# A change to a kernel

A Trainium2 kernel in Tile for eight cores. Each change is traced through the code before it is run; then its result is given, and at the end why.

## The inputs

From the reference program:

~~~python
D_MODEL = 1024
BATCH = 1
SEQ = 1024
DEPTH = 2
HEAD_DIM = 64
N_GROUPS = 4
GROUP_WIDTH = D_MODEL // N_GROUPS
N_GROUP_HEADS = GROUP_WIDTH // HEAD_DIM
N_IN_SLICES = 13
D_IN = N_IN_SLICES * GROUP_WIDTH
D_FF = 4 * D_MODEL
CONV_WIDTH = 4
RG_LRU_C = 8.0
RET_CHUNK = 128
HGRN_CHUNK = 64
SB_BLOCK = 128
ROPE_BASE = 10000.0
LN_EPS = 1e-5
NORM_EPS = 1e-6
GATE_FLOOR = 1e-30
DEEPNORM_ALPHA = (2 * DEPTH) ** 0.25
DEEPNORM_BETA = (8 * DEPTH) ** -0.25
kernel_name = "hybrid_rglru_retention_stickbreak_hgrn2"
_drawn_inputs = setup_float32
def setup_float32(seed: int = 0) -> dict:
    key = jax.random.key(0)
    ks = jax.random.split(key, 24)
    f32 = jnp.float32
    nrm = lambda k, shape, s: jax.random.normal(k, shape, f32) * s
    lam_u = jax.random.uniform(ks[10], (DEPTH, GROUP_WIDTH), f32, minval=0.9, maxval=0.999)
    lam_p = lam_u ** (1.0 / RG_LRU_C)
    return {
        "x": jax.random.normal(ks[0], (BATCH, SEQ, D_MODEL), f32),
        "ln_in_g": 1.0 + nrm(ks[1], (D_MODEL,), 0.02),
        "ln_in_b": nrm(ks[2], (D_MODEL,), 0.02),
        "w_in": nrm(ks[3], (DEPTH, D_MODEL, D_IN), D_MODEL ** -0.5),
        "conv_w": nrm(ks[4], (DEPTH, CONV_WIDTH, GROUP_WIDTH), CONV_WIDTH ** -0.5),
        "conv_b": nrm(ks[5], (DEPTH, GROUP_WIDTH), 0.02),
        "rg_wa": nrm(ks[6], (DEPTH, N_GROUP_HEADS, HEAD_DIM, HEAD_DIM), HEAD_DIM ** -0.5),
        "rg_ba": nrm(ks[7], (DEPTH, N_GROUP_HEADS, HEAD_DIM), 0.1),
        "rg_wx": nrm(ks[8], (DEPTH, N_GROUP_HEADS, HEAD_DIM, HEAD_DIM), HEAD_DIM ** -0.5),
        "rg_bx": nrm(ks[9], (DEPTH, N_GROUP_HEADS, HEAD_DIM), 0.1),
        "rg_lambda": jnp.log(lam_p) - jnp.log1p(-lam_p),
        "ret_norm_g": 1.0 + nrm(ks[11], (DEPTH, GROUP_WIDTH), 0.02),
        "hgrn_lb_logits": nrm(ks[12], (DEPTH, GROUP_WIDTH), 0.5),
        "hgrn_norm_g": 1.0 + nrm(ks[13], (DEPTH, GROUP_WIDTH), 0.02),
        "w_out": nrm(ks[14], (DEPTH, D_MODEL, D_MODEL), D_MODEL ** -0.5 * DEEPNORM_BETA),
        "ln1_g": 1.0 + nrm(ks[15], (DEPTH, D_MODEL), 0.02),
        "ln1_b": nrm(ks[16], (DEPTH, D_MODEL), 0.02),
        "w_up": nrm(ks[17], (DEPTH, D_MODEL, D_FF), D_MODEL ** -0.5),
        "w_down": nrm(ks[18], (DEPTH, D_FF, D_MODEL), D_FF ** -0.5 * DEEPNORM_BETA),
        "ln2_g": 1.0 + nrm(ks[19], (DEPTH, D_MODEL), 0.02),
        "ln2_b": nrm(ks[20], (DEPTH, D_MODEL), 0.02),
    }
def setup_float32(seed=0):
    import zlib
    import numpy as np
    out = dict(_drawn_inputs(seed))
    spreads = {}
    factors = {'conv_b': 3.026, 'rg_ba': 8.0, 'rg_bx': 8.0, 'ret_norm_g': 8.0, 'hgrn_norm_g': 8.0}
    for name, (base, spread) in spreads.items():
        noise = np.random.default_rng([zlib.crc32(name.encode()), seed]).standard_normal(out[name].shape)
        drawn = base * np.exp(spread * noise) if base else spread * noise
        out[name] = __import__('jax').numpy.asarray(drawn.astype(out[name].dtype))
    for name, factor in factors.items():
        out[name] = (out[name] * factor).astype(out[name].dtype)
    return out
def setup_inputs():
    return {k: jnp.asarray(v).astype(jnp.bfloat16) for k, v in setup_float32(0).items()}
~~~

## The kernel

This version passes the check below. Parts that the changes do not touch are left out, as marked.

~~~python
import contextlib
import math
import ml_dtypes
import numpy as np
import concourse.bass as bass
from concourse import mybir
from concourse.libnrt import PhysicalAddress
from concourse.replica_groups import get_dma_mask_from_physical, get_hbm_peer, logical_to_physical_core_id
BF = mybir.dt.bfloat16
F32 = mybir.dt.float32
AF = mybir.ActivationFunctionType
OP = mybir.AluOpType
GROUPS = [list(range(8))]
ALPHA = 4.0 ** 0.25
NEG = -1e30
AX, AG_, RQ, RK, RV, RG, SQ, SK, SV, DQ, DF, DV, DG = range(13)
def input_shard_spec():
    return {"x": (None, ("core_a", "core_b", "hbm"), None), "w_up": (None, None, "hbm"), "w_down": (None, "hbm", None)}
def _constants():
    i = np.arange(128)
    ident = np.eye(128)
    tri = -(i[:, None] >= i[None, :]).astype(np.float64)
    negones = -np.ones((128, 128))
    same = (i[:, None] // 64 == i[None, :] // 64).astype(np.float64)
# ... lines 25 to 77 left out
NSLOT = 20
COLS = ((0, 512), (512, 256), (768, 256))
DEPTH_DMA = 3
KORD = (0, 1, 5, 2, 3, 6, 4, 7)
def kernel(tc, ins, outs):
    nc = tc.nc
    V, S, T, P = nc.vector, nc.scalar, nc.tensor, nc.gpsimd
# ... lines 85 to 92 left out
    with contextlib.ExitStack() as st:
# ... lines 94 to 98 left out
        def bank(dt=F32, n=512):
            return pp.tile([128, n], dt, tag="ps", name="ps")
        def bank2():
            return pp.tile([128, 2, 512], F32, tag="pb", name="pb", bufs=2)
        def t2(name, dt=BF, n=256):
            return ap.tile([128, n], dt, tag=name, name=name)
# ... lines 105 to 109 left out
        cb = cp.tile([128, 1344], BF, name="cb")
        pc = cp.tile([128, 316], F32, name="pc")
        cf = cp.tile([128, 768], F32, name="cf")
        identf = cp.tile([128, 128], F32, name="identf")
        rows = {}
        def src_of(l, kind, i):
            if kind == "in":
                return ins["w_in"][l, :, 256 * i : 256 * i + 256].rearrange("(k p) c -> p k c", p=128)
            if kind == "up":
                return ins["w_up"][l, :, 256 * i : 256 * i + 256].rearrange("(k p) c -> p k c", p=128)
            w = ins["w_out" if kind == "out" else "w_down"]
            return w[l, 256 * i : 256 * i + 256, :].rearrange("(k p) c -> p k c", p=128)
        units, dmas = {}, []
        state = {"next": 0, "live": 0}
        def bounded(d):
            if len(dmas) >= DEPTH_DMA:
                tc.add_manual_dep(
                    d.ins,
                    dmas[-DEPTH_DMA].ins.name,
                    mybir.DependencyInfo(mybir.DependencyClass.Sync, mybir.DependencyReason.DATA),
                    reason="bounded weight prefetch",
                )
            dmas.append(d)
        def pump():
            while state["next"] < len(stream):
                l, kind, i = stream[state["next"]]
                if kind in ("in", "up", "out", "down"):
# ... lines 137 to 140 left out
                    t_ = wp.tile(shape, BF, name="w", tag="w", bufs=NSLOT)
# ... lines 142 to 145 left out
                elif kind == "row":
                    t_ = cp.tile([128, 1024], BF, name=i + str(l), tag="lnv" + i[-1], bufs=2)
# ... lines 148 to 160 left out
        def done_unit():
            state["live"] -= 1
            pump()
        zrow = cp.tile([1, 512], BF, name="zrow")
        V.memset(zrow[:], 0.0)
        preld = cp.tile([128, 1], F32, name="preld")
        V.memset(preld[:], 0.0)
        S.activation(preld[:], preld[:], AF.Softplus)
        xt = ap.tile([128, 1024], BF, name="xt", tag="xt")
        nc.sync.dma_start(out=xt[:], in_=x[0, :, :])
        nc.sync.dma_start(out=cb[:, 0:128], in_=cb_d[:, 0:128])
        lnrow_in = cp.tile([16, 128], BF, name="lnrow_in")
        for q, nm in enumerate(("ln_in_g", "ln_in_b")):
            nc.scalar.dma_start(out=lnrow_in[8 * q : 8 * q + 8, :], in_=ins[nm][:].rearrange("(k p) -> k p", p=128))
        lnrow = cp.tile([64, 128], BF, name="lnrow")
        prow = cp.tile([44, 128], BF, name="prow")
        gw = {nm: cp.tile([128, 2, 2, 128], BF, name=nm) for nm in ("rg_wa", "rg_wx")}
        for nm in gw:
            P.memset(gw[nm][:], 0.0)
        def load_params():
            pr = lambda nm, pat, **kw: ins[nm].rearrange(pat, **kw)
            nc.scalar.dma_start(out=prow[0:16, :], in_=ins["conv_w"][:, :, :].rearrange("l t (j p) -> (l t j) p", p=128))
            nc.scalar.dma_start(out=prow[16:20, :], in_=ins["conv_b"][:, :].rearrange("l (j p) -> (l j) p", p=128))
            nc.scalar.dma_start(out=prow[20:24, :], in_=ins["rg_ba"][:, :, :].rearrange("l (j u) i -> (l j) (u i)", u=2))
            nc.scalar.dma_start(out=prow[24:28, :], in_=ins["rg_bx"][:, :, :].rearrange("l (j u) i -> (l j) (u i)", u=2))
            for q, nm in enumerate(("rg_lambda", "ret_norm_g", "hgrn_lb_logits", "hgrn_norm_g")):
                nc.scalar.dma_start(
                    out=prow[28 + 4 * q : 32 + 4 * q, :], in_=ins[nm][:, :].rearrange("l (j p) -> (l j) p", p=128)
                )
        load_params()
        def load_gates():
            for nm in gw:
                for u in range(2):
                    nc.gpsimd.dma_start(
                        out=gw[nm][64 * u : 64 * u + 64, :, :, 64 * u : 64 * u + 64],
                        in_=ins[nm][:, :, :, :].rearrange("l (j u) i o -> u i l j o", u=2)[u],
                    )
        def load_lnrows():
            for q, nm in enumerate(("ln1_g", "ln1_b", "ln2_g", "ln2_b")):
                nc.gpsimd.dma_start(
                    out=lnrow[16 * q : 16 * q + 16, :], in_=ins[nm][:, :].rearrange("l (k p) -> (l k) p", p=128)
                )
# ... lines 203 to 231 left out
        mhalf = cp.tile([128, 8], F32, name="mhalf")
        with tc.issue_after(pid_ins):
            V.memset(mhalf[:], -0.5)
        sufp = cp.tile([128, 2, 128], F32, name="sufp")
        V.memset(sufp[:, :, 127:128], 1.0)
        zeros = cp.tile([128, 128], F32, name="zeros")
        V.memset(zeros[:], 0.0)
        kvr = cp.tile([128, 8, 512], BF, name="kvr")
        cxr = cp.tile([128, 9, 6], BF, name="cxr")
        V.memset(cxr[:, 0, :], 0.0)
        h1p = cp.tile([128, 8, 128], BF, name="h1p")
        prt = cp.tile([128, 1024], BF, name="prt")
        sst32 = cp.tile([128, 130], F32, name="stt")
        rgs = cp.tile([128, 4], F32, name="rgs")
        fhx = cp.tile([128, 2, 2, 8], F32, name="fhx")
        V.memset(fhx[:], 0.0)
        addx = cp.tile([128, 2, 8], F32, name="addx")
        V.memset(addx[:], 0.0)
        V.memset(addx[:, :, 0:1], 1.0)
        ssts = [cp.tile([128, 2, 128], BF, name=f"sst{c_}") for c_ in range(2)]
        for t_ in ssts:
            P.memset(t_[:], 0.0)
        dwr = cp.tile([128, 8, 2, 128], BF, name="dwr")
        lncol = cp.tile([128, 80], F32, name="lncol")
        par = cp.tile([128, 44], F32, name="par")
        pcol = lambda base, l, j: par[:, base + 2 * l + j : base + 2 * l + j + 1]
        def lncols(nm, l, k):
            if nm == "ln_in":
                return lncol[:, k : k + 1], lncol[:, 8 + k : 9 + k]
            b_ = 16 if nm == "ln1" else 48
            return lncol[:, b_ + 8 * l + k : b_ + 8 * l + k + 1], lncol[:, b_ + 16 + 8 * l + k : b_ + 17 + 8 * l + k]
        def ln_stats(src, add=None):
            stt = sp.tile([128, 3, 6], F32, tag="bn", name="bn")
            for c, (c0, w_) in enumerate(COLS):
                if add is not None:
                    add(c, slice(c0, c0 + w_))
                V.bn_stats(stt[:, c, :], src[:, c0 : c0 + w_])
            mv = sp.tile([128, 2], F32, tag="mv", name="mv")
            lastmm["aggr"] = V.bn_aggr(mv[:], stt[:].rearrange("p a b -> p (a b)"))
            rs = sp.tile([128, 1], F32, tag="rs", name="rs")
            V.tensor_scalar_add(rs[:], mv[:, 1:2], 1e-5)
            lastmm["pow"] = P.tensor_tensor(rs[:], rs[:], mhalf[:, 0:1], OP.pow)
            return mv[:, 0:1], rs[:]
        def layer_norm(src, nm, l, add=None, pre=None, act=True):
# ... lines 276 to 278 left out
            n = ap.tile([128, 1024], BF, tag="ln_n", name="ln_n")
            hT = ap.tile([128, 8, 128], BF, tag="hT", name="hT")
            nmr = sp.tile([128, 1], F32, tag="nmr", name="nmr")
# ... lines 282 to 298 left out
            def residual():
                g, b = rows[nm + "_g", l], rows[nm + "_b", l]
                h = ap.tile([128, 1024], F32, tag="hres", name="hres")
                for c in range(2):
                    cs = slice(512 * c, 512 * c + 512)
                    with tc.issue_after(hT_ins.ins):
                        V.tensor_scalar(h[:, cs], src[:, cs], mean, rs, OP.subtract, OP.mult)
                    P.tensor_tensor(h[:, cs], h[:, cs], g[:, cs], OP.mult)
                    lastmm["hres"] = P.tensor_tensor(h[:, cs], h[:, cs], b[:, cs], OP.add)
                return h
            return hT, residual
        def rstd(o2, nm, after):
# ... lines 311 to 316 left out
            v4 = sp.tile([128, 4], F32, tag="v4" + nm, name="v4")
# ... lines 318 to 320 left out
            r4 = t2(nm, F32)
            def finish(after):
                with tc.issue_after(lastmm[after].ins):
                    lastmm["r4" + nm] = V.tensor_copy(
                        r4[:].rearrange("p (h e) -> p h e", h=4), v4[:].unsqueeze(2).to_broadcast([128, 4, 64])
                    )
                rps = bank2()[:, 0, :]
                for j in range(2):
                    T.transpose(rps[:, 128 * j : 128 * j + 128], r4[:, 128 * j : 128 * j + 128], identf[:])
                return rps
            return finish
        def open_bank():
            ps = bank()
            T.matmul(ps[:], lhsT=zrow[:, 0:128], rhs=zrow[:], start=True, stop=False)
            return ps
        lastmm = {}
        def keep_warm(n, rhs=None):
            ps = bank2()
            for q in range(n):
                if rhs is not None:
                    for c in range(4):
                        T.matmul(ps[:, q % 2, 128 * c : 128 * c + 128], lhsT=ident, rhs=rhs, start=True, stop=True)
                else:
                    T.matmul(ps[:, q % 2, :], lhsT=ident, rhs=cb[:, 0:512], start=True, stop=True)
        def last_trigger():
            return next(
                i for i in reversed(nc.cur_bb.bb.instructions)
                if isinstance(i, mybir.InstRemoteDMABroadcastHostgenTriggerAnt)
            )
        open_ps = {}
        def mixers(l, hT, residual):
            def half(s_, part):
                w = units[l, "in", s_]
                if part == 0:
                    open_ps[s_] = bank()
                ps = open_ps[s_]
                if s_ in (SV, DV, RV):
                    for k in range(4 * part, 4 * part + 4):
                        T.matmul(ps[:, 0:256], lhsT=hT[:, k, :], rhs=w[:, k, :], start=k == 0, stop=k == 7)
                else:
                    js = slice(128 * part, 128 * part + 128)
                    for k in range(8):
                        T.matmul(ps[:, js], lhsT=w[:, k, js], rhs=hT[:, k, :], start=k == 0, stop=k == 7)
                if part:
                    done_unit()
                return ps
            def proj(s_):
                half(s_, 0)
                return half(s_, 1)
            xa = ap.tile([128, 2, 132], BF, tag="xa", name="xa")
            cxs = ap.tile([128, 6], BF, tag="cxs", name="cxs")
            dcw = ap.tile([128, 8, 128], BF, tag="dcw", name="dcw")
            tf, f0, kr = t2("tf", F32), t2("f0", F32), t2("kr")
            kr0 = ap.tile([128, 256], BF, tag="x2t", name="kr0")
            dq, qf = t2("dq"), t2("qf")
            kvs = ap.tile([128, 512], BF, tag="kvs", name="kvs")
            sq, dv, rv = t2("sq"), t2("dv"), t2("rv")
            trig, hs = {}, {}
            def step_ax(ps):
                S.copy(xa[:, :, 3:131], j2(ps[:, 0:256]))
                if l == 0:
                    param_cols()
                V.tensor_copy(j2(cxs[:]), xa[:, :, 128:131])
                with tc.collective(replica_groups=GROUPS, shared_outs=[cxr[:]], sems=1, stream="cx") as cc:
                    inc = cc.remote_dma_broadcast_einops(
                        cxr[:, 1:9, :], cxs[:], remote_sem=cc.sems[0], repeat="R p f -> S p R f"
                    )
                    trig["cx"] = last_trigger()
                    cc.wait_inc(cc.sems[0], inc, acquire=[cxr[:]])
                hs["after"] = trig["cx"]
                with tc.issue_after(trig["cx"]):
                    P.tensor_tensor(
                        dcw[:],
# ... lines 394 to 397 left out
            def step_df(ps):
# ... lines 399 to 412 left out
                V.tensor_scalar_max(f0[:], f0[:], 1e-30)
                with tc.issue_after(hs["after"]):
                    P.tensor_copy(kr0[:], kr[:])
            stt = sst32[:, 0:128].bitcast(BF)
            sc = sst32[:, 128:130]
            amask = []
            amall = ap.tile([128, 8, 512], BF, tag="ffT", name="amall")
            segs = [f0]
            def halo():
                V.tensor_copy(
                    xa[:, :, 0:3], cxr[:, bass.ds(pid_v, 1), :].rearrange("p o (j t) -> p (o j) t", j=2)
                )
            def step_dq(ps):
                S.copy(dq[:], ps[:, 0:256])
                qf_ins = V.tensor_mul(qf[:], dq[:], f0[:])
                if l:
                    with tc.issue_after(qf_ins.ins):
                        halo()
                    products()
            def products():
                for lv in range(1, 8):
                    sv = segs[-1][:].rearrange("p (b w) -> p b w", w=2)
                    if lv < 7:
                        ns = ap.tile([128, 256 >> lv], F32, tag=f"seg{lv}", name=f"seg{lv}")
                        V.tensor_mul(ns[:], sv[:, :, 0], sv[:, :, 1])
                        segs.append(ns)
                    else:
                        V.tensor_mul(sc[:, 0:2], sv[:, :, 0], sv[:, :, 1])
            def later(v, lv):
                return v.rearrange("p (b w m) -> p b w m", w=2, m=1 << (lv - 1))[:, :, 1, :]
            def level(lv):
                sps = bank2()
                n = 64 if lv else 128
                for j in range(2):
                    for u in range(2):
                        us = slice(64 * u, 64 * u + 64)
                        js = slice(128 * j, 128 * j + 128)
                        T.matmul(
                            sps[:, u, n * j : n * j + n],
                            lhsT=kr[us, js],
                            rhs=later(qf[us, js], lv) if lv else dq[us, js],
                            start=True,
                            stop=True,
                        )
                if lv > 0:
                    m = 1 << (lv - 1)
                    nb = 128 // m
                    qv = qf[:].rearrange("p (b w m) -> p b w m", w=2, m=m)
                    kv = kr[:].rearrange("p (b w m) -> p b w m", w=2, m=m)
                    sv = segs[lv - 1][:].rearrange("p (b w) -> p b w", w=2)
                    bc = lambda v: v.unsqueeze(2).to_broadcast([128, nb, m])
                    V.tensor_mul(qv[:, :, 1, :], qv[:, :, 1, :], bc(sv[:, :, 0]))
                    hs["ins"] = V.tensor_mul(kv[:, :, 0, :], kv[:, :, 0, :], bc(sv[:, :, 1]))
                am = amall[:, lv, 0 : 4 * n]
                amv = am.rearrange("p (u j t) -> p u j t", u=2, j=2)
                msk = hmask[lv].unsqueeze(1).unsqueeze(1).to_broadcast([128, 2, 2, n])
                spv = sps[:, :, 0 : 2 * n]
                if lv % 2:
                    raw = sp.tile([128, 256], BF, tag="relu", name="hraw")
                    S.copy(raw[:].rearrange("p (u c) -> p u c", u=2), spv)
                    with tc.issue_after(hs["after"]):
                        P.tensor_tensor(amv, raw[:].rearrange("p (u j t) -> p u j t", u=2, j=2), msk, OP.mult)
                else:
                    V.tensor_mul(amv, spv.rearrange("p u (j t) -> p u j t", j=2), msk)
                amask.append(am)
            def rope1(s_, scale):
                ps = open_ps[s_]
                raw = ap.tile([128, 256], BF, tag="rraw", name="rraw", bufs=2)
                V.tensor_scalar_mul(raw[:], ps[:, 0:256], scale)
                c_ = t2("rcos", F32)
                with tc.issue_after(hs["after"]):
                    P.tensor_tensor(j2(c_[:]), j2(raw[:]), cosT.unsqueeze(1).to_broadcast([128, 2, 128]), OP.mult)
                return raw, c_
            def rope2(raw, c_, nm):
                pp_ = bank()
                T.matmul(pp_[:, 0:256], lhsT=perm, rhs=raw[:], start=True, stop=True)
                s2 = t2("rsin", F32)
                V.tensor_mul(j2(s2[:]), j2(pp_[:, 0:256]), sinT.unsqueeze(1).to_broadcast([128, 2, 128]))
                r_ = t2(nm)
                lastmm[nm] = V.tensor_add(r_[:], c_[:], s2[:])
                return r_
            def gate(s_, nm):
                ps = proj(s_)
                g_ = t2(nm)
                S.copy(g_[:], ps[:, 0:256])
                return g_
            def silu2(g_, nm):
                t_ = t2(nm)
                S.activation(t_[:], g_[:], AF.Tanh, scale=0.5)
                return t_
            def silu_mul(g_, t_, o, after, key):
                with tc.issue_after(lastmm[after].ins):
                    V.scalar_tensor_tensor(g_[:], t_[:], 1.0, g_[:], OP.add, OP.mult)
                    lastmm[key] = V.tensor_mul(g_[:], o[:, 0:256], g_[:])
            blks = [None, 6, 5, 4, 3, 2, 1, 0]
            lall = ap.tile([128, 4, 2, 2, 256], BF, tag="lall", name="lall")
# ... lines 509 to 530 left out
            def masked_act(dst, ps, q, fn):
                for kk in range(2):
                    kb = blks[2 * q + kk]
                    kw = {} if kb is None else {"bias": sbias[:, kb : kb + 1]}
                    ins_ = S.activation(dst[:, q, :, kk, :], ps[:, :, 256 * kk : 256 * kk + 256], fn, **kw)
                return ins_
            def stick_z(q):
                ps = bank2()
                zmm(ps, q, False)
                return masked_act(lall, ps, q, AF.Softplus)
            def step_k(ps):
                S.copy(kvs[:, 0:256], ps[:, 0:256])
            def step_v(ps):
                S.copy(kvs[:, 256:512], ps[:, 0:256])
            def exchange_kv():
                with tc.collective(replica_groups=GROUPS, shared_outs=[kvr[:]], sems=1, stream="kv") as cc:
                    inc = cc.remote_dma_broadcast_einops(
                        kvr[:], kvs[:], remote_sem=cc.sems[0], repeat="R p f -> S p R f"
                    )
                    trig["kv"] = last_trigger()
                    cc.wait_inc(cc.sems[0], inc, acquire=[kvr[:]])
                if l:
                    hs["after"] = trig["kv"]
            def build_dwr():
                S.copy(identf[:], ident)
                if True:
                    for c in range(2):
                        P.tensor_tensor(
                            dwr[:, :, c, :],
                            ident.unsqueeze(1).to_broadcast([128, 8, 128]),
                            wret[:, :, c : c + 1].to_broadcast([128, 8, 128]),
                            OP.mult,
                        )
# ... lines 564 to 566 left out
            def conv():
                ps = bank()
                for j in range(2):
                    for k in range(4):
# ... lines 571 to 581 left out
            def gate_mms():
                gps = bank()
                for j in range(2):
                    for q_, nm in enumerate(("rg_wa", "rg_wx")):
                        T.matmul(
                            gps[:, 256 * q_ + 128 * j : 256 * q_ + 128 * j + 128],
                            lhsT=gw[nm][:, l, j, :],
                            rhs=xc[:, 128 * j : 128 * j + 128],
                            start=True,
                            stop=True,
                        )
                return gps
            def rg_gates(gps, j):
                js = slice(128 * j, 128 * j + 128)
                q_ = 2 * l + j
                S.activation(tr[:, js], gps[:, js], AF.Tanh, scale=0.5, bias=hb[:, 2 * l + j : 2 * l + j + 1])
                S.activation(ta[:, js], tr[:, js], AF.Tanh, scale=ls4[:, 4 + q_ : 5 + q_], bias=ls4[:, 4 + q_ : 5 + q_])
                S.activation(a[:, js], tr[:, js], AF.Exp, scale=ls4[:, q_ : q_ + 1], bias=ls4[:, q_ : q_ + 1])
                S.activation(
                    ti[:, js], gps[:, 256 + 128 * j : 384 + 128 * j], AF.Tanh, scale=0.5,
                    bias=hb[:, 4 + 2 * l + j : 5 + 2 * l + j],
                )
            def step_q(ps):
                S.mul(sq[:], ps[:, 0:256], 0.125)
            def step_dv(ps):
                V.tensor_copy(dv[:], ps[:, 0:256])
            kend = ap.tile([128, 256], BF, tag="silu_t", name="kend")
            def suffix_keys():
                with after(hs["ins"].ins if l else None):
                    for j in range(2):
                        V.tensor_tensor_scan(
                            sufp[:, j, 126::-1], j2(f0[:])[:, j, 127:0:-1], zeros[:, 0:127], 1.0, OP.mult, OP.add
                        )
                    lastmm["kend"] = V.tensor_mul(j2(kend[:]), j2(kr0[:]), sufp[:])
            rkrow, krow = t2("rkrow"), t2("krow")
            def key_rows():
                ktp = bank(BF, 1024)
                for j in range(2):
                    T.transpose(ktp[:, 128 * j : 128 * j + 128], rk[:, 128 * j : 128 * j + 128], ident)
                    T.transpose(ktp[:, 256 + 128 * j : 384 + 128 * j], kend[:, 128 * j : 128 * j + 128], ident)
                V.tensor_mul(
                    rkrow[:].rearrange("p (h d) -> p h d", h=4),
                    ktp[:, 0:256].rearrange("p (h d) -> p h d", h=4),
                    kdec.unsqueeze(2).to_broadcast([128, 4, 64]),
                )
                V.tensor_copy(krow[:], ktp[:, 256:512])
            str32 = ap.tile([128, 8, 130], F32, tag="str", name="str")
            str_ = str32[:, :, 0:128].bitcast(BF)
            scr = str32[:, :, 128:130]
            def states():
                kvps = bank()
                for q_, (kk_, vv_) in enumerate(((rkrow, rv), (krow, dv))):
                    for h in range(4):
                        j, u = h // 2, h % 2
                        T.matmul(
                            kvps[64 * u : 64 * u + 64, 128 * q_ + 64 * j : 128 * q_ + 64 + 64 * j],
                            lhsT=kk_[:, 64 * h : 64 * h + 64],
                            rhs=vv_[:, 64 * h : 64 * h + 64],
                            start=True,
                            stop=True,
                        )
                V.tensor_copy(stt, kvps[:, 0:256])
                with tc.collective(replica_groups=GROUPS, shared_outs=[str32[:]], sems=1, stream="st") as cc:
                    inc = cc.remote_dma_broadcast_einops(
                        str32[:], sst32[:], remote_sem=cc.sems[0], repeat="R p f -> S p R f"
                    )
                    trig["st"] = last_trigger()
                    cc.wait_inc(cc.sems[0], inc, acquire=[str32[:]])
            lsuf = ap.tile([128, 4, 2, 2, 256], BF, tag="lsuf", name="lsuf")
            def suffix_logs():
                for q in range(1, 4):
                    prev = lall[:, 0, :, 0, :] if q == 1 else lsuf[:, q - 1, :, 1, :]
                    V.tensor_add(lsuf[:, q, :, 0, :], prev, lall[:, q - 1, :, 1, :])
                    V.tensor_add(lsuf[:, q, :, 1, :], lsuf[:, q, :, 0, :], lall[:, q, :, 0, :])
            wall = ap.tile([128, 4, 2, 2, 256], BF, tag="wall", name="wall")
            def phase2(q):
                ps = bank2()
                c0 = 256 if q == 0 else 0
                for u in range(2):
                    T.matmul(
                        ps[:, u, :], lhsT=tri, rhs=lall[:, q, u].rearrange("p k c -> p (k c)"),
                        start=True, stop=False,
                    )
                for u in range(2):
                    rhs = lall[:, 0, u, 0, :] if q == 0 else lsuf[:, q, u].rearrange("p k c -> p (k c)")
                    T.matmul(ps[:, u, c0:], lhsT=negones, rhs=rhs, start=False, stop=False)
                zmm(ps, q, True)
                masked_act(wall, ps, q, AF.Exp)
# ... lines 670 to 672 left out
            rgr = ap.tile([128, 8, 4], F32, tag="rgr", name="rgr")
            def after(ins_):
                return tc.issue_after(ins_) if l else contextlib.nullcontext()
            def newton(E):
                if E is P:
                    P.tensor_tensor(nt[:], yv[:], yv[:], OP.mult)
                    P.tensor_tensor(nt[:], nt[:], ny[:], OP.mult)
                    P.tensor_scalar(nt[:], nt[:], -0.5, 1.5, OP.mult, OP.add)
                    P.tensor_tensor(yv[:], nt[:], yv[:], OP.mult)
                else:
                    V.tensor_mul(nt[:], yv[:], yv[:])
                    V.scalar_tensor_tensor(nt[:], ny[:], -0.5, nt[:], OP.mult, OP.mult)
                    return V.scalar_tensor_tensor(yv[:], nt[:], 1.5, yv[:], OP.add, OP.mult).ins
            def rg_newton():
                nonlocal ny, yv, nt
                yv, ny, nt = t2("tf", F32), t2("f0", F32), t2("tr", F32)
                with after(trig["kv"]):
                    P.tensor_tensor(sqv[:], a[:], a[:], OP.mult)
                with after(lastmm["rk"].ins if l else None):
                    V.scalar_tensor_tensor(sqv[:], sqv[:], 1.0, ta[:], OP.add, OP.mult)
                    V.tensor_scalar_max(ny[:], sqv[:], 1e-30)
                    V.tensor_scalar(
                        yv[:].bitcast(mybir.dt.int32), ny[:].bitcast(mybir.dt.int32), -0.5, float(0x5F3759DF), OP.mult, OP.add
                    )
                    for j in range(2):
                        js = slice(128 * j, 128 * j + 128)
                        V.tensor_tensor_scan(pl[:, js], a[:, js], zeros[:], 1.0, OP.mult, OP.add)
                    V.tensor_copy(rgs[:, 0:2], j2(pl[:])[:, :, 127])
                    V.scalar_tensor_tensor(u_[:], ti[:], 1.0, xc[:], OP.add, OP.mult)
                with after(trig["kv"]):
                    newton(P)
            def rg_chain():
                with after(trig["newton"]):
                    V.scalar_tensor_tensor(sqv[:], sqv[:], 0.0, yv[:], OP.max, OP.mult)
                    V.scalar_tensor_tensor(u_[:], u_[:], 0.5, sqv[:], OP.mult, OP.mult)
                    for j in range(2):
                        js = slice(128 * j, 128 * j + 128)
                        V.tensor_tensor_scan(hl[:, js], a[:, js], u_[:, js], 0.0, OP.mult, OP.add)
                    lastmm["rgl"] = V.tensor_copy(rgs[:, 2:4], j2(hl[:])[:, :, 127])
            def rg_exchange():
                with after(lastmm["rqd"].ins if l else None):
                    with tc.collective(replica_groups=GROUPS, shared_outs=[rgr[:]], sems=1, stream="rg") as cc:
                        inc = cc.remote_dma_broadcast_einops(
                            rgr[:], rgs[:], remote_sem=cc.sems[0], repeat="R p f -> S p R f"
                        )
                        trig["rg"] = last_trigger()
                        cc.wait_inc(cc.sems[0], inc, acquire=[rgr[:]])
            if l == 0:
# ... lines 721 to 727 left out
                step_q(proj(SQ))
                with tc.issue_after(lastmm["kend"].ins):
                    halo()
                conv()
                gps = gate_mms()
                rg_gates(gps, 0)
                rg_gates(gps, 1)
                S.activation(preld[:], preld[:], AF.Softplus)
                rg_newton()
                trig["newton"] = newton(V)
                rg_chain()
                stick_z(0)
                step_dq(proj(DQ))
                level(0)
                stick_z(1)
                half(DV, 0)
                level(1)
                step_dv(half(DV, 1))
                stick_z(2)
                half(RK, 0)
                level(2)
                stick_z(3)
                S.activation(preld[:], preld[:], AF.Exp)
                half(RK, 1)
                rk_ = rope1(RK, 0.125)
                suffix_logs()
                rg_exchange()
                level(3)
                half(RV, 0)
                rk = rope2(*rk_, "rk")
                phase2(0)
                S.copy(rv[:], half(RV, 1)[:, 0:256])
                level(4)
                key_rows()
                phase2(1)
                half(RQ, 0)
                states()
                with tc.issue_after(trig["st"]):
                    build_dwr()
                level(5)
                half(RQ, 1)
                rq_ = rope1(RQ, 1.0)
                level(6)
                phase2(2)
                g_a = gate(AG_, "g_a")
                level(7)
                phase2(3)
            else:
                ps = open_ps["first"]
                for k in KORD:
                    for q, s_ in enumerate((AX, AX, DF, DF)):
                        js = slice(128 * (q % 2), 128 * (q % 2) + 128)
                        T.matmul(
                            ps[:, 128 * q : 128 * q + 128], lhsT=units[l, "in", s_][:, k, js], rhs=hT[:, k, :],
                            start=False, stop=k == 7 and q == 3,
                        )
# ... lines 784 to 787 left out
                step_dq(proj(DQ))
                half(SK, 0)
                level(0)
                step_k(half(SK, 1))
                half(SV, 0)
                level(1)
                step_v(half(SV, 1))
                exchange_kv()
                conv()
                half(SQ, 0)
                level(2)
                gps = gate_mms()
                ps = half(SQ, 1)
                rg_gates(gps, 0)
                step_q(ps)
                half(DV, 0)
                level(3)
                rg_gates(gps, 1)
                S.activation(preld[:], preld[:], AF.Softplus)
                step_dv(half(DV, 1))
                half(RK, 0)
                level(4)
                half(RK, 1)
                rk_ = rope1(RK, 0.125)
                suffix_keys()
                half(RV, 0)
                rk = rope2(*rk_, "rk")
                stick_z(0)
                S.copy(rv[:], half(RV, 1)[:, 0:256])
                stick_z(1)
                key_rows()
                level(5)
                half(RQ, 0)
                states()
                stick_z(2)
                level(6)
                half(RQ, 1)
                rq_ = rope1(RQ, 1.0)
                g_a = gate(AG_, "g_a")
                stick_z(3)
                level(7)
            if l:
                rg_newton()
            rq = rope2(*rq_, "rq")
            if l:
                with tc.issue_after(lastmm["rq"].ins):
                    trig["newton"] = newton(V)
            g_r = gate(RG, "g_r")
            g_d = gate(DG, "g_d")
            if l == 0:
                late_lncols()
                late_params()
            rqd = t2("rqd")
            with tc.issue_after(trig["st"]):
                lastmm["rqd"] = P.tensor_tensor(j2(rqd[:]), j2(rq[:]), qdec, OP.mult)
            sps = [bank(), bank()]
            for h in range(4):
                j, u = h // 2, h % 2
                us = slice(64 * u, 64 * u + 64)
                T.matmul(
                    sps[u][:, 128 * j : 128 * j + 128],
                    lhsT=rk[us, 128 * j : 128 * j + 128],
                    rhs=rq[us, 128 * j : 128 * j + 128],
                    start=True,
                    stop=True,
                )
            ram = ap.tile([128, 512], BF, tag="ram", name="ram")
            for u in range(2):
                cu = slice(256 * u, 256 * u + 256)
                V.tensor_mul(ram[:, cu], sps[u][:, 0:256], dec[:, cu])
            if l:
                suffix_logs()
            def suffix_weights(c, f):
# ... lines 861 to 864 left out
                wx = ap.tile([128, 2, 8], F32, tag=f"wx{c}", name=f"wx{c}")
# ... lines 866 to 869 left out
                w = ap.tile([128, 8, 2], F32 if c else BF, tag=f"wm{c}", name=f"wm{c}")
                V.tensor_mul(w[:], wx[:, :, ::-1].rearrange("p c i -> p i c"), wmask[:, :, 0:2])
                return w
            prd = ap.tile([128, 8, 128], BF, tag="prd", name="prd")
            if l:
                rg_chain()
            with after(lastmm["rgl"].ins):
                wst = suffix_weights(0, scr)
            prv = V.tensor_tensor(
# ... lines 879 to 883 left out
            if l:
                rg_exchange()
            def gelu_products():
                P.tensor_tensor(x2[:], g_a[:], g_a[:], OP.mult)
                P.tensor_scalar(x2[:], x2[:], 0.044715, 1.0, OP.mult, OP.add)
                lastmm["x2"] = P.tensor_tensor(x2[:], x2[:], g_a[:], OP.mult)
            x2, th = t2("x2"), t2("th")
            if l == 0:
                gelu_products()
            with tc.issue_after(trig["rg"] if l else lastmm["x2"].ins):
                hres = residual()
            ya = t2("ya")
            def rg_finish():
                wrg = suffix_weights(1, rgr[:, :, 0:2])
                hp = ap.tile([128, 2, 8], F32, tag="hp", name="hp")
                hin = ap.tile([128, 2], F32, tag="hin", name="hin")
                V.tensor_mul(hp[:].rearrange("p c r -> p r c"), rgr[:, :, 2:4], wrg[:])
                lastmm["hin"] = V.reduce_sum(hin[:], hp[:], axis=mybir.AxisListType.X)
                return hin
            def rg_apply(hin):
                for j in range(2):
                    js = slice(128 * j, 128 * j + 128)
                    V.scalar_tensor_tensor(hl[:, js], pl[:, js], hin[:, j : j + 1], hl[:, js], OP.mult, OP.add)
                lastmm["ya"] = V.scalar_tensor_tensor(ya[:], hl[:], 0.5, g_a[:], OP.mult, OP.mult)
            def wv(q):
                if q == 0:
# ... lines 910 to 922 left out
            def inter(c_, qt, ams, vt, mid=None):
                ops = bank()
                for j in range(2):
                    if j and mid is not None:
# ... lines 927 to 944 left out
            def gain_mul(y, rst, base, g_, key):
                for j in range(2):
                    js = slice(128 * j, 128 * j + 128)
                    lastmm[key] = V.scalar_tensor_tensor(
                        y[:, js], rst[:, js], pcol(base, l, j), g_[:, js], OP.mult, OP.mult
                    )
            if l:
                phase2(0)
            if l:
                with tc.issue_after(lastmm["rqd"].ins):
                    gelu_products()
            t_r = silu2(g_r, "x2t")
            t_d = silu2(g_d, "silu_t")
            if l:
                phase2(1)
            cps_ = [bank(), bank()]
            for c in range(2):
                for R in range(8):
# ... lines 963 to 966 left out
            if l:
                phase2(2)
            S.activation(th[:], x2[:], AF.Tanh, scale=math.sqrt(2.0 / math.pi))
            for R in range(8):
                T.matmul(cps_[1][:, 0:128], lhsT=ident, rhs=prd[:, R, :], start=R == 0, stop=R == 7)
            for c in range(2):
                for u in range(2):
                    us = slice(64 * u, 64 * u + 64)
                    sst_ins = V.tensor_copy(
                        ssts[c][us, :, us], cps_[c][us, 0:128].rearrange("p (j e) -> p j e", j=2)
                    )
            with tc.issue_after(sst_ins.ins):
                V.scalar_tensor_tensor(g_a[:], th[:], 1.0, g_a[:], OP.add, OP.mult)
                hin = rg_finish()
                rg_apply(hin)
            if l:
                phase2(3)
            ops = inter(0, rqd, [(0, ram[:])], rv)
            ob = t2("ob")
            S.copy(ob[:], ops[:, 0:256])
            yps = bank()
            for q in range(3):
                wv(q)
            cps = bank()
            T.matmul(cps[:, 0:256], lhsT=center, rhs=ob[:], start=True, stop=True)
            o2 = t2("o2")
# ... lines 993 to 1003 left out
            yc = t2("yc")
            S.copy(yc[:], yps[:, 0:256])
            if l == 0:
                seen = sp.tile([128, 1], F32, tag="seen", name="seen")
                with tc.issue_after(lastmm["powrcos"].ins):
                    P.tensor_tensor(seen[:], kvr[:, 0, 0:1], rgr[:, 0, 0:1], OP.mult)
            wps = [bank() for _ in COLS]
            def wo(m, y, c, first=False, last=False):
                c0, n = COLS[c]
                for j in range(2):
                    T.matmul(
                        wps[c][:, 0:n], lhsT=y[:, 128 * j : 128 * j + 128],
                        rhs=units[l, "out", m][:, j, c0 : c0 + n],
                        start=first and j == 0, stop=last and j == 1,
                    )
# ... lines 1019 to 1033 left out
        MANUAL = {mybir.EngineType.PE, mybir.EngineType.Activation}
        ls4 = cp.tile([128, 8], F32, name="ls4")
        with tc.manual_schedule(engines=MANUAL):
            tpar = bank(BF, 1024)
            def in_cols():
                warm = bank2()
                for q in range(8):
                    T.matmul(warm[:, q % 2, :], lhsT=zrow[:, 0:128], rhs=zrow[:], start=True, stop=True)
                T.transpose(tpar[:, 0:16], lnrow_in[:, :], ident[0:16, 0:16])
                with tc.issue_after(lastmm["aggr"].ins):
                    V.tensor_copy(lncol[:, 0:16], tpar[:, 0:16])
                keep_warm(6, ident)
            hT, residual = layer_norm(xt, "ln_in", 0, pre=in_cols, act=False)
            with tc.issue_after(lastmm["pow"].ins):
                load_gates()
                load_lnrows()
        hb = cp.tile([128, 20], F32, name="hb")
        lbd = cp.tile([128, 2], F32, name="lbd")
        def param_cols():
            tpp = bank(BF, 1024)
            T.transpose(tpp[:, 0:44], prow[:, :], ident[0:44, 0:44])
            V.tensor_copy(par[:], tpp[:, 0:44])
            S.activation(ls4[:, 0:4], par[:, 28:32], AF.Softplus, scale=-1.0)
            V.tensor_scalar_mul(ls4[:, 4:8], ls4[:, 0:4], 4.0)
            V.tensor_scalar_mul(ls4[:, 0:4], ls4[:, 0:4], -4.0)
            V.tensor_scalar_mul(hb[:, 0:8], par[:, 20:28], 0.5)
            V.tensor_scalar_mul(par[:, 32:36], par[:, 32:36], 0.5)
            V.tensor_scalar_mul(par[:, 40:44], par[:, 40:44], 0.5)
            lastmm["par"] = V.tensor_sub(lbd[:], par[:, 38:40], par[:, 36:38])
        def late_params():
            V.tensor_scalar(hb[:, 10:12], lbd[:], 0.25, 0.75, OP.mult, OP.add)
            V.tensor_scalar(hb[:, 14:16], lbd[:], -0.25, 0.25, OP.mult, OP.add)
            V.tensor_scalar_mul(hb[:, 18:20], hb[:, 14:16], -1.0)
        def late_lncols():
            tpl = bank(BF, 1024)
            T.transpose(tpl[:, 0:64], lnrow[:, :], ident[0:64, 0:64])
            V.tensor_copy(lncol[:, 16:80], tpl[:, 0:64])
        def to_partner(dst, src, stream):
            with tc.collective(replica_groups=GROUPS, shared_outs=[dst], sems=1, stream=stream) as cc:
                for arm in tc.SwitchCoreId([mybir.EngineType.Pool], n=128):
                    peer = get_hbm_peer(arm.pa)
                    cc.remote_dma(
                        dst, src, remote_sem=cc.sems[0], pid=peer.peer_pid, routing_id=peer.peer_routing_id,
                        dma_engine_mask=peer.peer_dma_mask,
                    )
                cc.wait_inc(cc.sems[0], 16, acquire=[dst])
        def ffn_up(l, q, src, ffT, first=None):
            for g in range(4):
# ... lines 1082 to 1103 left out
                rl = sp.tile([128, 512], BF, tag="relu", name="relu")
# ... lines 1105 to 1110 left out
            def down(k, c):
                c0, n = cols[c]
                T.matmul(
                    dps[c][:, 0:n], lhsT=ffT[:, 16 * q + k, :],
                    rhs=units[l, "down", k // 2][:, k % 2, c0 : c0 + n],
                    start=k == 0, stop=k == 15,
                )
# ... lines 1118 to 1129 left out
        def layer(l, hT, residual):
            with tc.manual_schedule(engines=MANUAL):
                wps, hres = mixers(l, hT, residual)
                r1 = ap.tile([128, 1024], F32, tag="res", name="res")
                up0 = open_bank()
                keep_warm(12)
                h1T, residual1 = layer_norm(
                    r1, "ln1", l,
                    lambda c, cs: V.scalar_tensor_tensor(
                        r1[:, cs], hres[:, cs], ALPHA, wps[c][:, 0 : COLS[c][1]], OP.mult, OP.add
                    ),
                )
            to_partner(h1p[:], h1T[:], f"h1{l}")
            with tc.manual_schedule(engines=MANUAL):
                h1res = residual1()
                ffT = ap.tile([128, 32, 128], BF, tag="ffT", name="ffT")
                if l == 1:
                    fin_tiles()
                ffn_up(l, 0, h1T, ffT, up0)
                ffn_up(l, 1, h1p, ffT)
                dps = ffn_down(l, 1, ffT)
                pout = ap.tile([128, 1024], BF, tag="ln_n", name="pout")
                V.tensor_copy(pout[:, 0:512], dps[0][:])
                S.copy(pout[:, 512:1024], dps[1][:])
            to_partner(prt[:], pout[:], f"pt{l}")
            with tc.manual_schedule(engines=MANUAL):
                dps = ffn_down(l, 0, ffT)
                r2 = ap.tile([128, 1024], F32, tag="res", name="res")
                for c in range(2):
                    cs = slice(512 * c, 512 * c + 512)
                    V.scalar_tensor_tensor(h1res[:, cs], h1res[:, cs], ALPHA, prt[:, cs], OP.mult, OP.add)
                def add(c, cs):
                    V.tensor_add(r2[:, cs], h1res[:, cs], dps[c][:, 0 : COLS[c][1]])
                if l == 0:
                    open_ps["first"] = open_bank()
                    keep_warm(9)
                    return layer_norm(r2, "ln2", l, add)
            return r2, add
        hT, residual = layer(0, hT, residual)
        fin = []
        def fin_tiles():
            with tc.issue_after(lastmm["hres"].ins):
                for c in range(2):
                    fin.append(ap.tile([128, 8, 512], BF, tag="lall" if c else "wall", name=f"fin{c}"))
                    P.memset(fin[c][:], 0.0)
# ... lines 1175 to 1177 left out
        h = ap.tile([128, 1024], BF, tag="ln_n", name="hfin")
        nf = ap.tile([128, 1024], F32, tag="hres", name="nfin")
# ... lines 1180 to 1205 left out
~~~

## The check

Each version is built for the chip and then run in the instruction-level simulator with its race detector on. The run must end, and the outputs must be finite and agree with the reference within bounds. A version can fail by a data race, a semaphore race, a deadlock, NaN or inf, wrong values, a read of memory that it has not written, or a refusal by the build. The simulator fills memory that was never written with NaN and refuses most reads of bytes that still belong to an earlier tile. Tile gives a tile its slot at its first write; tiles of one tag take their slots in the order in which the code first writes them, while other ready work may be reordered; a deadlock over slots is found when the kernel is built.

## Change 1, to the kernel above

~~~diff
--- before.py
+++ after.py
@@ -441,14 +441,14 @@
             def later(v, lv):
                 return v.rearrange("p (b w m) -> p b w m", w=2, m=1 << (lv - 1))[:, :, 1, :]
             def level(lv):
-                sps = bank2()
+                sps = bank()
                 n = 64 if lv else 128
                 for j in range(2):
                     for u in range(2):
                         us = slice(64 * u, 64 * u + 64)
                         js = slice(128 * j, 128 * j + 128)
                         T.matmul(
-                            sps[:, u, n * j : n * j + n],
+                            sps[:, 2 * n * u + n * j : 2 * n * u + n * j + n],
                             lhsT=kr[us, js],
                             rhs=later(qf[us, js], lv) if lv else dq[us, js],
                             start=True,
@@ -466,14 +466,14 @@
                 am = amall[:, lv, 0 : 4 * n]
                 amv = am.rearrange("p (u j t) -> p u j t", u=2, j=2)
                 msk = hmask[lv].unsqueeze(1).unsqueeze(1).to_broadcast([128, 2, 2, n])
-                spv = sps[:, :, 0 : 2 * n]
+                spv = sps[:, 0 : 4 * n]
                 if lv % 2:
                     raw = sp.tile([128, 256], BF, tag="relu", name="hraw")
-                    S.copy(raw[:].rearrange("p (u c) -> p u c", u=2), spv)
+                    S.copy(raw[:], spv)
                     with tc.issue_after(hs["after"]):
                         P.tensor_tensor(amv, raw[:].rearrange("p (u j t) -> p u j t", u=2, j=2), msk, OP.mult)
                 else:
-                    V.tensor_mul(amv, spv.rearrange("p u (j t) -> p u j t", j=2), msk)
+                    V.tensor_mul(amv, spv.rearrange("p (u j t) -> p u j t", u=2, j=2), msk)
                 amask.append(am)
             def rope1(s_, scale):
                 ps = open_ps[s_]
@@ -737,41 +737,42 @@
                 trig["newton"] = newton(V)
                 rg_chain()
                 stick_z(0)
+                stick_z(1)
                 step_dq(proj(DQ))
+                half(DV, 0)
+                stick_z(2)
+                step_dv(half(DV, 1))
                 level(0)
-                stick_z(1)
-                half(DV, 0)
-                level(1)
-                step_dv(half(DV, 1))
-                stick_z(2)
                 half(RK, 0)
-                level(2)
                 stick_z(3)
                 S.activation(preld[:], preld[:], AF.Exp)
                 half(RK, 1)
                 rk_ = rope1(RK, 0.125)
                 suffix_logs()
                 rg_exchange()
-                level(3)
+                level(1)
                 half(RV, 0)
                 rk = rope2(*rk_, "rk")
+                level(2)
                 phase2(0)
                 S.copy(rv[:], half(RV, 1)[:, 0:256])
+                key_rows()
+                level(3)
+                half(RQ, 0)
+                phase2(1)
+                states()
+                half(RQ, 1)
+                rq_ = rope1(RQ, 1.0)
                 level(4)
-                key_rows()
-                phase2(1)
-                half(RQ, 0)
-                states()
+                phase2(2)
+                rq = rope2(*rq_, "rq")
+                g_a = gate(AG_, "g_a")
+                level(5)
+                phase2(3)
+                level(6)
                 with tc.issue_after(trig["st"]):
                     build_dwr()
-                level(5)
-                half(RQ, 1)
-                rq_ = rope1(RQ, 1.0)
-                level(6)
-                phase2(2)
-                g_a = gate(AG_, "g_a")
                 level(7)
-                phase2(3)
             else:
                 ps = open_ps["first"]
                 for k in KORD:
@@ -828,8 +829,8 @@
                 level(7)
             if l:
                 rg_newton()
-            rq = rope2(*rq_, "rq")
             if l:
+                rq = rope2(*rq_, "rq")
                 with tc.issue_after(lastmm["rq"].ins):
                     trig["newton"] = newton(V)
             g_r = gate(RG, "g_r")
@@ -890,7 +891,7 @@
             x2, th = t2("x2"), t2("th")
             if l == 0:
                 gelu_products()
-            with tc.issue_after(trig["rg"] if l else lastmm["x2"].ins):
+            with tc.issue_after(trig["rg"] if l else lastmm["rqd"].ins):
                 hres = residual()
             ya = t2("ya")
             def rg_finish():
@@ -975,7 +976,7 @@
                     sst_ins = V.tensor_copy(
                         ssts[c][us, :, us], cps_[c][us, 0:128].rearrange("p (j e) -> p j e", j=2)
                     )
-            with tc.issue_after(sst_ins.ins):
+            with after(sst_ins.ins):
                 V.scalar_tensor_tensor(g_a[:], th[:], 1.0, g_a[:], OP.add, OP.mult)
                 hin = rg_finish()
                 rg_apply(hin)
~~~

### Trace

1. The diff, in order.
   - `level`: `sps = bank2()` (tag `pb`, `[128, 2, 512]`, two banks) becomes `bank()` (tag `ps`, `[128, 512]`, one bank). The matmul target moves from `sps[:, u, n*j : n*j+n]` to `sps[:, 2*n*u + n*j : 2*n*u + n*j + n]`.
   - `level` readers: `spv` becomes `sps[:, 0 : 4*n]`. The `S.copy` into `raw` is flat, and the `V.tensor_mul` view splits `(u j t)`.
   - Layer 0 order: `stick_z`, `level`, `half`, `key_rows`, `states` and `phase2` are interleaved anew. `build_dwr` moves after `level(6)`, and `rope2(*rq_, "rq")` moves up.
   - After the branch: `rope2` for `rq` runs only for `l`.
   - `residual` at layer 0 is queued behind `lastmm["rqd"]` instead of `lastmm["x2"]`.
   - `issue_after(sst_ins.ins)` becomes `after(sst_ins.ins)`, which adds no edge at layer 0.

2. Columns of the new layout. At `lv = 0`, n = 128: (j,u) = (0,0) takes columns 0:128, (0,1) takes 256:384, (1,0) takes 128:256 and (1,1) takes 384:512. All 512 fp32 columns, exactly 2 KiB, are used. At `lv = 1`, 4 and 7, n = 64: the targets are 0:64, 128:192, 64:128 and 192:256. No two overlap, and each matmul stays inside one bank.

3. Readers. At odd levels, `raw` is `[128, 256]` and `sps[:, 0:256]` has 256 columns, so the copy's shapes match; column 2nu + nj + t is what `amv`'s `(u j t)` expects. At `lv = 0`, 512 columns split as u=2, j=2, t=128, equal to `amv` and `msk`. The only PSUM tensor input of the multiply is `spv`, and `raw` is written in SBUF. Values and operands are legal.

4. Accumulation flags. Every matmul has `start=True, stop=True`, and each clears the written-bits of the whole bank. Does the second one damage the first? It clears bits, not data, and no later matmul of the tile adds to earlier columns. Closed by `start=True, stop=True` on all four.

5. Which part of the array does each matmul use? `us = slice(64 * u, 64 * u + 64)`, with `lhsT=kr[us, js]` and `rhs=later(qf[us, js], lv)` or `dq[us, js]`. For u = 0 the operands start at partition 0 and contract over 64 rows, which is row groups 0 and 1. For u = 1 they start at partition 64, row groups 2 and 3. These are different row tiles. The output is `sps[:, ...]`, all 128 partitions, so both cover the same four quadrants.

6. Do two row tiles meet in one bank? Issue order at `lv = 0` is (0,0), (0,1), (1,0), (1,1), alternating rows 0:64, 64:128, 0:64, 64:128. Before the diff, u = 0 wrote `sps[:, 0, ...]` and u = 1 wrote `sps[:, 1, ...]`, separate 2 KiB banks. After it, all four write one bank. The Trainium skill's TensorE page says matmuls in different row groups run concurrently, starting about 4 ns apart, with ordered starts and ends. With N = 128 or 64 columns each stream far outlasts that gap.

7. Does something order the pair? The skill's PSUM page states that different row tiles may not access one PSUM bank at the same time, that software must synchronise them, and that two TensorE writes from different row tiles of one tiling mode into one bank and quadrant raise the collision error, at four or more columns per matmul. The widths here are 128 and 64. Between (0,0) and (0,1) the code holds no other instruction and no wait: the loop body is a single `T.matmul`. Tile gives two TensorE instructions queue order only, which does not keep row tiles apart. The suspicion stands.

8. Other places with row tiles, as a comparison. The retention scores use `sps = [bank(), bank()]` and write `sps[u]`, one bank for each u. `gate_mms` contracts all 128 rows with block weights. `states` contracts 128 rows and separates u by output partitions 64u:64u+64, which are column tiles and may share a bank. The changed `level` is the printed place where two row tiles share a bank, eight times in layer 0 and eight in layer 1. `zmm` is left out.

9. PSUM slots under the new order. The `ps` tag's count is in left-out lines. Does an open `ps` tile block itself? Layer 0: `half(RV, 0)` opens one, `rope2` takes one and `level(2)` takes one, then `half(RV, 1)` finishes. The tile before, from `level(1)`, is freed by an `S.copy` that stands earlier in the ScalarE order, and `rope2`'s by `V.tensor_mul`. At most about three or four tiles are alive. In layer 1, SQ, `level(2)` and `gps` overlap, and `conv`'s readers are not all printed. No printed cycle of waits appears, though the pool size cannot be confirmed.

10. `rq` moved. At layer 0 `rq_ = rope1(RQ, 1.0)` precedes `rope2(*rq_, "rq")`; at layer 1 the `if l` arm assigns it. Both arms bind `rq` before `rqd` and the scores read it. `rcos` is reused after `rk`'s add, in code order.

11. `build_dwr` moved. It needs `trig["st"]`, set in `states()`, which now stands earlier. `identf` and `dwr` have their printed uses after the branch or in `rstd`'s `finish`, called later. No read precedes the write.

12. `kr`, `qf` and `segs`. `level(lv)` issues its matmuls before the `V.tensor_mul` that rescales `kr` and `qf`. Levels still run 0 to 7, and `products()` precedes them in left-out or earlier lines; `key_rows` takes `kend`, built from `kr0`, so its move past levels changes no value.

13. The two ordering edges. `lastmm["rqd"]` is set earlier in the same layer, so the new edge points backwards. Dropping the `sst_ins` edge leaves `g_a`, `rgr` and `hl` tracked as tile data dependencies, and the exchange's `acquire=[rgr[:]]` still guards the read.

14. Weighing. The shapes, slots and moved calls close as far as printed. The fault in `level` does not depend on the schedule: PE runs in written order, the pairs are adjacent, and nothing separates u = 0 from u = 1 in the shared bank. It is met at layer 0's `level(0)`, before any wrong number could reach an output. The forecast is a PSUM bank conflict between TensorE writes of two row tiles; a slot deadlock at build is the lesser alternative.

Verdict before the run: it fails with a data race (chance of passing: 8 in 100).

### Result

The version failed with a data race.

~~~text
concourse.bass_interp.WorkerRaceCondition: Worker process crashed during simulation: 1 (exit code 1), 2 (exit code 1), 3 (exit code 1), 4 (exit code 1), 5 (exit code 1), 6 (exit code 1), 7 (exit code 1), 8 (exit code 1)
Worker 1 raised bass_rust.PsumBankConflict: PSUM bank conflict (core 0): PE WRITE(ps_616) and the earlier PE WRITE(ps_616) both use PSUM bank 1, partitions 0-31, and nothing orders them: the earlier instruction is PE instruction #354 and engine PE is only synchronized with PE instructions through #320. PSUM collision: two Tensor Engine matmuls from different row tiles (stationary operands at SBUF partitions 0 and 64, tiling mode 64x128) write the same PSUM bank quadrant (partitions 0-127 and 0-127) without ordering. The PE array runs different row tiles of one tiling mode concurrently; on trn2 [cut]
Prior Instruction I-617 :  PE Matmult wait:S[Activation_88]>=25 out=[dt.float32@ps_616_set:[[512, 128], [1, 128]]] in=[dt.bfloat16@dq_333_set:[[256, 64], [1, 128]], dt.bfloat16@kr_331_set:[[256, 64], [1, 128]]] start_tensor_calc=True stop_tensor_calc=True tile_size=(64, 128) tile_position=(0, 0) ldweights=False  layer=timed_kernel
Current Instruction I-618 :  PE Matmult out=[dt.float32@ps_616_set+256:[[512, 128], [1, 128]]] in=[dt.bfloat16@dq_333_set+16384:[[256, 64], [1, 128]], dt.bfloat16@kr_331_set+16384:[[256, 64], [1, 128]]] start_tensor_calc=True stop_tensor_calc=True tile_size=(64, 128) tile_position=(64, 0) ldweights=False  layer=timed_kernel
Prior Instruction Traceback:
File "kernel.py", line 1169, in kernel
hT, residual = layer(0, hT, residual)
File "kernel.py", line 1133, in layer
wps, hres = mixers(l, hT, residual)
File "kernel.py", line 745, in mixers
level(0)
File "kernel.py", line 450, i
~~~

## Trying a fix

Steps 5 to 7 found this: `ps_616` is the `bank()` of `level(0)`. I-617 is (j,u) = (0,0), tile position (0, 0); I-618 is (0,1), position (64, 0), offset 256 = 2nu, same bank. Each u needs its own `ps` bank, leaving `pb` free.

~~~diff
--- before.py
+++ after.py
@@ -442,5 +442,5 @@
                 return v.rearrange("p (b w m) -> p b w m", w=2, m=1 << (lv - 1))[:, :, 1, :]
             def level(lv):
-                sps = bank()
+                sps = [bank(), bank()]
                 n = 64 if lv else 128
                 for j in range(2):
@@ -449,5 +449,5 @@
                         js = slice(128 * j, 128 * j + 128)
                         T.matmul(
-                            sps[:, 2 * n * u + n * j : 2 * n * u + n * j + n],
+                            sps[u][:, n * j : n * j + n],
                             lhsT=kr[us, js],
                             rhs=later(qf[us, js], lv) if lv else dq[us, js],
@@ -467,12 +467,18 @@
                 amv = am.rearrange("p (u j t) -> p u j t", u=2, j=2)
                 msk = hmask[lv].unsqueeze(1).unsqueeze(1).to_broadcast([128, 2, 2, n])
-                spv = sps[:, 0 : 4 * n]
+                spv = [sps[u][:, 0 : 2 * n] for u in range(2)]
                 if lv % 2:
                     raw = sp.tile([128, 256], BF, tag="relu", name="hraw")
-                    S.copy(raw[:], spv)
+                    for u in range(2):
+                        S.copy(raw[:, 2 * n * u : 2 * n * u + 2 * n], spv[u])
                     with tc.issue_after(hs["after"]):
                         P.tensor_tensor(amv, raw[:].rearrange("p (u j t) -> p u j t", u=2, j=2), msk, OP.mult)
                 else:
-                    V.tensor_mul(amv, spv.rearrange("p (u j t) -> p u j t", u=2, j=2), msk)
+                    for u in range(2):
+                        V.tensor_mul(
+                            amv[:, u, :, :],
+                            spv[u].rearrange("p (j t) -> p j t", j=2),
+                            hmask[lv].unsqueeze(1).to_broadcast([128, 2, n]),
+                        )
                 amask.append(am)
             def rope1(s_, scale):
~~~

Two live tiles have two banks, so the row tiles no longer meet. The readers keep the (u j t) order. The new risk is slots: `pb` holds four of eight banks, so `ps` likely has four. RV, `rope2` and `level(2)` need four, as do `gps`, DV and `level(3)` in layer 1. A second fault in the new order, never reached before, is the larger doubt. Chance of passing: 80 in 100.

The patched version passed the check.

The patched version passed the check; it was not run on a chip. It cures the fault: each u has its own `ps` bank, and the diff writes no ordering edge between the row tiles. `level` stays off `pb` and the new order stays. Given up are the single bank and the single `S.copy` or `V.tensor_mul` per level. The forecast's "`ps` likely has four" guessed at left-out lines; the pass shows only that the slots suffice. No other printed place needs mending.

## Why change 1 failed

The Trainium skill's PSUM page gives the rule: two matmuls from different row tiles must not write one bank at the same time, and software must order them. Issue order on PE does not separate row tiles. Before the change `sps[:, u, ...]` protected these lines: each u's 512 fp32 columns are one 2 KiB bank. The page measured the collision error at four or more columns per matmul, so a chip would be harmed as well. This kernel on a chip: not run.

The trace in hindsight. The forecast before the change was run was right. Steps 5 to 7 decided it.

Step 2 is right: the targets it lists for n = 64 hold for every level from 1 to 7. One slip, step 11: it speaks of printed uses of `dwr`, but no line that reads `dwr` is printed, so its order against the reads rested on left-out lines.

Step 9 rested on left-out lines too: its "three or four tiles" counts one bank for each `level`. The patched version takes two from `ps` and still built and passed. The failing version was also built and reached the simulator; a deadlock over slots is found at the build, so the lesser alternative of step 14 is excluded. Step 8's contrast with `sps[u]` holds, and the patched `level` has that same form. Steps 10 to 13 concern lines that the patched version keeps, and they raised no failure.

To carry over. When matmul outputs are packed from two PSUM banks into one, check the partitions where the stationary operands start: disjoint columns do not protect a bank quadrant that two row tiles of one tiling mode write without a wait or an explicit drain between them.
